# A change to a kernel

A Trainium2 kernel in raw Bass. Each change is traced through the code before it is run; then its result is given, and at the end why.

## The inputs

From the reference program:

~~~python
D_MODEL = 1024
BATCH = 1
SEQ = 1024
DEPTH = 1
ATT_HEADS = 8
ATT_HEAD_DIM = 64
ATT_WIDTH = ATT_HEADS * ATT_HEAD_DIM
Q_BLOCK = 128
FORGET_BIAS_CENTER = 2.0
GM_GROUPS = 4
GM_GROUP_DIM = 128
GM_WIDTH = GM_GROUPS * GM_GROUP_DIM
GM_CHUNK = 128
PEER_HEADS = 8
PEER_KEY_DIM = 256
PEER_HALF = PEER_KEY_DIM // 2
N_KEYS = 128
N_EXPERTS = N_KEYS * N_KEYS
PEER_TOPK = 16
PEER_TOK_BLOCK = 128
IN_COLS = 3 * ATT_WIDTH + ATT_HEADS + 2 * GM_WIDTH + 2 * D_MODEL
SPLIT_POINTS = (ATT_WIDTH, 2 * ATT_WIDTH, 3 * ATT_WIDTH, 3 * ATT_WIDTH + ATT_HEADS,
                3 * ATT_WIDTH + ATT_HEADS + 2 * GM_WIDTH,
                3 * ATT_WIDTH + ATT_HEADS + 2 * GM_WIDTH + D_MODEL)
EPS = 1e-6
kernel_name = "fox_gmlp_peer_adaln_hybrid"
_drawn_inputs = setup_inputs
def setup_inputs(seed: int = 0) -> dict:
    key = jax.random.key(seed)
    ks = jax.random.split(key, 20)
    nrm = jax.random.normal
    L, D = DEPTH, D_MODEL
    return {
        "x": nrm(ks[0], (BATCH, SEQ, D), jnp.float32),
        "c": nrm(ks[1], (BATCH, D), jnp.float32),
        "w_mod": nrm(ks[2], (L, D, 6 * D), jnp.float32) * (0.5 * D ** -0.5),
        "b_mod": nrm(ks[3], (L, 6 * D), jnp.float32) * 0.02,
        "norm1_g": 1.0 + 0.05 * nrm(ks[4], (L, D), jnp.float32),
        "w_in": nrm(ks[5], (L, D, IN_COLS), jnp.float32) * D ** -0.5,
        "b_forget": FORGET_BIAS_CENTER + 0.5 * nrm(ks[6], (L, ATT_HEADS), jnp.float32),
        "ln_v_g": 1.0 + 0.05 * nrm(ks[7], (L, GM_WIDTH), jnp.float32),
        "w_spatial": nrm(ks[8], (L, GM_GROUPS, GM_CHUNK, GM_CHUNK), jnp.float32) * GM_CHUNK ** -0.5,
        "b_spatial": 1.0 + 0.1 * nrm(ks[9], (L, GM_GROUPS, GM_CHUNK), jnp.float32),
        "w_branch_a": nrm(ks[10], (L, ATT_WIDTH, D), jnp.float32) * ATT_WIDTH ** -0.5,
        "w_branch_b": nrm(ks[11], (L, GM_WIDTH, D), jnp.float32) * GM_WIDTH ** -0.5,
        "w_out": nrm(ks[12], (L, D, D), jnp.float32) * D ** -0.5,
        "norm2_g": 1.0 + 0.05 * nrm(ks[13], (L, D), jnp.float32),
        "w_query": nrm(ks[14], (L, D, PEER_HEADS * PEER_KEY_DIM), jnp.float32) * D ** -0.5,
        "sub_keys": nrm(ks[15], (L, PEER_HEADS, 2, N_KEYS, PEER_HALF), jnp.float32) * PEER_HALF ** -0.5,
        "expert_u": nrm(ks[16], (L, N_EXPERTS, D), jnp.float32) * D ** -0.5,
        "expert_v": nrm(ks[17], (L, N_EXPERTS, D), jnp.float32) * PEER_HEADS ** -0.5,
        "final_g": 1.0 + 0.05 * nrm(ks[18], (D,), jnp.float32),
    }
def setup_inputs(seed=0):
    import zlib
    import numpy as np
    out = dict(_drawn_inputs(seed))
    spreads = {}
    factors = {'b_mod': 3.358,
     'norm1_g': 4.522,
     'b_forget': 2.716,
     'ln_v_g': 8.0,
     'b_spatial': 4.318,
     'norm2_g': 14.066}
    for name, (base, spread) in spreads.items():
        noise = np.random.default_rng([zlib.crc32(name.encode()), seed]).standard_normal(out[name].shape)
        drawn = base * np.exp(spread * noise) if base else spread * noise
        out[name] = __import__('jax').numpy.asarray(drawn.astype(out[name].dtype))
    for name, factor in factors.items():
        out[name] = (out[name] * factor).astype(out[name].dtype)
    return out
~~~

## The kernel

This version passes the check below. Parts that the changes do not touch are left out, as marked.

~~~python
from contextlib import ExitStack
import concourse.bass as bass
from concourse import mybir
F32 = mybir.dt.float32
F32R = mybir.dt.float32r
BF16 = mybir.dt.bfloat16
F16 = mybir.dt.float16
U32 = mybir.dt.uint32
ALU = mybir.AluOpType
ACT = mybir.ActivationFunctionType
AX = mybir.AxisListType
P = 128
D = 1024
SEQ = 1024
KD = D // P
TT = SEQ // P
HALF = 512
NH, DH = 8, 64
AW = NH * DH
GG, GD = 4, 128
GW = GG * GD
PH, TOPK, NKEYS = 8, 16, 128
# ... lines 23 to 25 left out
CW = 256
# ... lines 27 to 31 left out
DENSE = SEQ - GATHERED * P
HD = DENSE // 2
# ... lines 34 to 39 left out
class Core:
    def __init__(self, nc, ctx):
        self.nc, self.ctx, self.kept = nc, ctx, KEEP
        self.early, self.early_sems = ExitStack(), []
        self.second, self.second_sems = ExitStack(), []
        self.psum = ctx.enter_context(nc.psum_tensor("psum", [P, 8, HALF], F32))
        self.bank = [self.psum[:, n, :] for n in range(8)]
# ... lines 47 to 74 left out
    def at(self, name, kb, shape, dt=F32):
# ... lines 76 to 79 left out
    if n - start == 1:
        yield start
    else:
        with eng.Fori(start, n) as i:
            yield i
class Halves:
    def __init__(self, core, name, kb_hi, kb_lo, shape):
        self.hi = core.at(name + "_hi", kb_hi, shape, F32R)
        self.lo = core.at(name + "_lo", kb_lo, shape, F32R)
def passes(w, x):
    return ((w.lo, x.hi), (w.hi, x.lo), (w.hi, x.hi))
class WeightRing:
    def __init__(self, core, tag, raw, hi, lo, cw=CW, free=4, lasting=False):
        self.FREE = free
        self.raw = [core.at(f"{tag}_raw{s}", raw[s], [P, KD, cw]) for s in range(2)]
        self.halves = [Halves(core, f"{tag}_w{s}", hi[s], lo[s], [P, KD, cw]) for s in range(2)]
        self.loaded = core.sems(f"{tag}_loaded", 2, lasting)
        self.hi_done = core.sems(f"{tag}_hi_done", 2, lasting)
        self.lo_done = core.sems(f"{tag}_lo_done", 2, lasting)
        self.products = core.sem(f"{tag}_products", lasting)
        self.evicted = core.sem(f"{tag}_evicted", lasting)
    def load(self, sp, s, i, parts, ahead=False):
# ... lines 102 to 104 left out
        for k, src in parts:
            n = src.shape[0] // P
            sp.dma_start(self.raw[s][:, k:k + n, :], src.rearrange("(k p) n -> p k n", p=P)).then_inc(self.loaded[s], 16)
    def split_hi(self, nc, act, s, i, unit, parts=1):
        act.wait_ge(self.loaded[s], (i + 1) * 16 * parts)
        act.wait_ge(self.products, unit + 1)
        nc.scalar.activation(self.halves[s].hi[:], self.raw[s][:], ACT.Copy).then_inc(self.hi_done[s], 1)
    def split_lo(self, unit_of, eng, s, i, unit):
        eng.wait_ge(self.hi_done[s], i + 2)
        eng.wait_ge(self.products, unit + 1)
        unit_of.tensor_tensor(self.halves[s].lo[:], self.raw[s][:], self.halves[s].hi[:].bitcast(F32),
# ... lines 116 to 121 left out
    def channels_unit(self, nc, pe, bank, s, nb, x, half, unit, kbs=range(KD), xk=0):
        self.unit(nc, pe, bank[:], unit, [
            (w[:, k, nb * P:(nb + 1) * P], v[:, k + xk, half * HALF:(half + 1) * HALF])
            for w, v in passes(self.halves[s], x) for k in kbs])
    def tokens_unit(self, nc, pe, bank, s, x, t, unit):
        self.unit(nc, pe, bank[:, 0:CW], unit, [
            (v[:, k, t * P:(t + 1) * P], w[:, k, :]) for w, v in passes(self.halves[s], x) for k in range(KD)])
    def unit(self, nc, pe, out, unit, operands):
        pe.wait_ge(self.evicted, unit + 1)
        for n, (lhsT, rhs) in enumerate(operands):
            last = nc.tensor.matmul(out, lhsT, rhs, start=n == 0, stop=n == len(operands) - 1)
        last.then_inc(self.products, 1)
def split(nc, hi, lo, src):
    nc.vector.tensor_copy(hi, src)
    nc.vector.drain()
    return nc.vector.tensor_tensor(lo, src, hi.bitcast(F32), ALU.subtract)
def finish_mod(nc, dve, t, columns, a, b, g, first, end, scale, shift):
    cols = slice(first * KD, end * KD)
# ... lines 140 to 145 left out
class Norm:
    def __init__(self, core, tag, xs, kb_xn, kb_squares, kb_tmp, kb_sums):
        self.xs, self.xn = xs, core.at(f"{tag}_xn", kb_xn, [P, TT, D])
        self.squares = core.at(f"{tag}_squares", kb_squares, [P, D])
        self.tmp = [core.at(f"{tag}_tmp{k}", kb_tmp + 2 * k, [P, HALF]) for k in range(4)]
        self.ss, self.root, self.rstd = (core.at(f"{tag}_s{k}", kb_sums + k / 8, [P, TT]) for k in range(3))
        self.ss_done, self.ms_done, self.root_done, self.xn_done, self.turned, self.affine, self.halved, self.saved = (
            core.sem(f"{tag}_{n}") for n in ("ss_done", "ms_done", "root_done", "xn_done", "turned", "affine", "halved", "saved"))
# ... lines 154 to 171 left out
class Begin:
    def __init__(self, nc, core, t, ring, sk, w_query, sub_keys, h):
        self.nc, self.core, self.t, self.ring, self.sk, self.w_query, self.sub_keys, self.h = nc, core, t, ring, sk, w_query, sub_keys, h
        self.sk_t = core.at("rt_sk_t", 144, [P, 2 * PH, NKEYS])
        self.sk_in, self.sk_turned, self.sc_copied = (core.sem(f"rt_{n}", RETRIEVE) for n in ("sk_in", "sk_turned", "sc_copied"))
    def sync(self, sp):
        self.ring.load(sp, 0, 0, [(0, self.w_query[0, :, 0:CW])], ahead=True)
# ... lines 179 to 194 left out
    def split_hi(self, act):
        for s in range(2):
            act.sem_inc(self.ring.hi_done[s], 1)
        act.sem_inc(self.ring.evicted, 2)
# ... lines 199 to 206 left out
class Middle:
    U = 8
    NC = D // CW
    def __init__(self, nc, core, t, x, w_a, w_b, w_out, y, yb_hi, yb_lo, m, h2, x2_dram, begin):
        self.nc, self.core, self.t, self.begin = nc, core, t, begin
        self.x, self.w_a, self.w_b, self.w_out, self.x2_dram = x, w_a, w_b, w_out, x2_dram
# ... lines 213 to 220 stand in the diff
        self.xs = [core.at(f"ro_xs{k}", 64 + 4 * k, [P, D]) for k in range(3)]
        self.xn = [core.at(f"ro_xn{k}", 76 + 4 * k, [P, D]) for k in range(2)]
        self.g1, self.scaled, self.squares = (core.at(f"ro_{n}", 84 + 4 * k, [P, D]) for k, n in enumerate(("g1", "scaled", "squares")))
        self.tmp = [core.at(f"ro_tmp{k}", 184 + 4 * k, [P, KD, P]) for k in range(2)]
        self.ss, self.root, self.rstd = (core.at(f"ro_s{k}", 192 + k / 8, [P, TT]) for k in range(3))
        self.loaded, self.hi_done, self.lo_done = core.sems("mg_loaded", 2), core.sem("mg_hi_done"), core.sem("mg_lo_done")
        self.products, self.evicted = core.sem("mg_products"), core.sem("mg_evicted")
        self.gate_in, self.gate_used = core.sems("mg_gate_in", 2), core.sem("mg_gate_used")
        self.out_loaded, self.out_hi = core.sems("ro_loaded", 2), core.sem("ro_hi")
        self.first_out_lo, self.next_out_lo = core.sem("ro_first_lo"), core.sem("ro_next_lo")
        self.out_products, self.tile_read, self.g_in = core.sem("ro_products"), core.sem("ro_tile_read"), core.sem("ro_g_in")
        self.x_in, self.x2_stored = core.sems("ro_x_in", 3), core.sems("ro_x2_stored", 3)
# ... lines 233 to 240 stand in the diff
            sp.wait_ge(self.hi_done, c - 1)
            sp.wait_ge(self.lo_done, c - 1)
        for n, w in enumerate((self.w_a, self.w_b)):
            sp.dma_start(self.raw[c % 2][:, 4 * n:4 * n + 4, :], w[0, :, cols].rearrange("(k p) n -> p k n", p=P)).then_inc(
                self.loaded[c % 2], 16)
    def load_gates(self, sp, c, b):
        n = 2 * c + b
        if n >= 2:
            sp.wait_ge(self.gate_used, 2 * (n - 1))
        sp.dma_start(self.gate[b][:], self.gates[c * CW + b * P:c * CW + (b + 1) * P]).then_inc(self.gate_in[b], 16)
    def load_out(self, sp, c):
        if c < 2:
            sp.wait_ge(self.hi_done, c + 3)
            sp.wait_ge(self.lo_done, c + 3)
# ... lines 255 to 261 stand in the diff
        if tile >= 3:
            sp.wait_ge(self.x2_stored[k], tile // 3 * 16)
            sp.wait_ge(self.xn_done, tile - 2)
        sp.dma_start(self.xs[k][:], self.x[tile * P:(tile + 1) * P, :]).then_inc(self.x_in[k], 16)
    def sync(self, sp):
        for c in range(1, self.NC):
# ... lines 268 to 270 left out
                self.load_gates(sp, c, b)
        self.load_out(sp, 0)
        self.load_out(sp, 1)
        sp.wait_ge(self.products, self.U * self.NC)
        sp.dma_start(self.g1[:], self.t.gate_rows[0:1, :].to_broadcast([P, D])).then_inc(self.g_in, 16)
        for tile in range(3):
# ... lines 277 to 283 stand in the diff
            sp.wait_ge(self.x2_done, tile + 1)
            sp.dma_start(self.x2_dram[tile * P:(tile + 1) * P, :], self.xs[k][:]).then_inc(self.x2_stored[k], 16)
            if 1 <= tile <= TT - 3:
                self.load_x(sp, tile + 2)
    def sync_end(self, sp):
        for k in range(3):
            sp.wait_ge(self.x2_stored[k], len(range(k, TT, 3)) * 16)
    def split_hi(self, act, c):
        act.wait_ge(self.loaded[c % 2], (c // 2 + 1) * 32)
        if c >= 2:
            act.wait_ge(self.products, self.U * (c - 1))
        self.nc.scalar.activation(self.halves[c % 2].hi[:], self.raw[c % 2][:], ACT.Copy).then_inc(self.hi_done, 1)
    def split_lo(self, eng, unit_of, c):
        eng.wait_ge(self.hi_done, c + 1)
        if c >= 2:
            eng.wait_ge(self.products, self.U * (c - 1))
        unit_of.tensor_tensor(self.halves[c % 2].lo[:], self.raw[c % 2][:], self.halves[c % 2].hi[:].bitcast(F32),
                              ALU.subtract).then_inc(self.lo_done, 1)
    def split_out_hi(self, act, c):
        act.wait_ge(self.out_loaded[c % 2], (c // 2 + 1) * 16)
        act.wait_ge(self.products, self.U * (3 if c == 0 else 4))
        self.nc.scalar.activation(self.out_halves[c].hi[:], self.raw[c % 2][:], ACT.Copy).then_inc(self.out_hi, 1)
    def split_out_lo(self, eng, unit_of, c):
        eng.wait_ge(self.out_hi, c + 1)
        unit_of.tensor_tensor(self.out_halves[c].lo[:], self.raw[c % 2][:], self.out_halves[c].hi[:].bitcast(F32),
# ... lines 309 to 311 left out
    def scalar(self, act):
        nc, t = self.nc, self.t
        for c in range(2, self.NC):
            self.split_hi(act, c)
        for c in range(self.NC):
# ... lines 317 to 344 left out
    def vector(self, dve):
        nc = self.nc
        for n in range(self.U * self.NC):
            c, j = n // self.U, n % self.U
            b, half, side = j // 4, j // 2 % 2, j % 2
            to, k = slice(half * HALF, (half + 1) * HALF), 2 * (j // 2 % 2)
            dve.wait_ge(self.products, n + 1)
            dve.wait_ge(self.gate_in[b], (c + 1) * 16)
            nc.vector.tensor_tensor(self.part[k + side][:], self.core.bank[j % 4], self.gate[b][:, side, to],
# ... lines 354 to 363 stand in the diff
            ps = self.core.psum[:, 2 * (tile % 2):2 * (tile % 2) + 2, :].rearrange("p b n -> p (b n)")
            dve.wait_ge(self.out_products, self.tile_end[tile])
            nc.vector.tensor_tensor(self.scaled[:], ps, self.g1[:], ALU.mult).then_inc(self.tile_read, 1)
            dve.drain()
            dve.wait_ge(self.x_in[tile % 3], (tile // 3 + 1) * 16)
            nc.vector.tensor_tensor(self.xs[tile % 3][:], self.xs[tile % 3][:], self.scaled[:], ALU.add).then_inc(self.x2_done, 1)
        def normed(tile):
            at = slice(tile, tile + 1)
# ... lines 372 to 379 left out
        def halve(tile):
            cols = slice(tile * P, (tile + 1) * P)
            dve.wait_ge(self.affine, tile + 1)
            split(nc, self.h2.hi[:, :, cols], self.h2.lo[:, :, cols], self.tmp[tile % 2][:]).then_inc(self.halved, 1)
# ... lines 384 to 396 left out
    def tensor(self, pe):
        nc = self.nc
        for n in range(self.U * self.NC):
            c, j = n // self.U, n % self.U
            b, half, side = j // 4, j // 2 % 2, j % 2
            tokens, w = slice(half * HALF, (half + 1) * HALF), self.halves[c % 2]
# ... lines 403 to 405 left out
            if n >= 4:
                pe.wait_ge(self.evicted, n - 3)
            out = self.core.bank[j % 4]
            if side:
                out = out.rearrange("p (c t) -> p c t", c=4)
                hi = [self.yb_hi[:, k, tokens].rearrange("p (c t) -> p c t", c=4) for k in range(4)]
                lo = [self.yb_lo[:, half * 4:half * 4 + 4, k * GD:(k + 1) * GD] for k in range(4)]
            else:
                hi, lo = [self.y.hi[:, k, tokens] for k in range(4)], [self.y.lo[:, k, tokens] for k in range(4)]
            ops = [(a[:, 4 * side + k, b * P:(b + 1) * P], v[k]) for a, v in ((w.lo, hi), (w.hi, lo), (w.hi, hi)) for k in range(4)]
            for i, (lhsT, rhs) in enumerate(ops):
                last = nc.tensor.matmul(out, lhsT, rhs, start=i == 0, stop=i == len(ops) - 1)
            last.then_inc(self.products, 1)
        def turn(tile):
            pe.wait_ge(self.xn_done, tile + 1)
            if tile >= 2:
                pe.wait_ge(self.affine, tile - 1)
            for k in range(KD):
# ... lines 424 to 445 stand in the diff
        pe.wait_ge(self.halved, TT // 2)
        self.begin.query(pe, 0)
        pe.wait_ge(self.tile_read, TT)
        for n in range(2):
            self.begin.turn(pe, n)
# ... lines 451 to 454 left out
    def gpsimd(self, pool):
        for c in range(2, self.NC):
            self.split_lo(pool, self.nc.gpsimd, c)
        self.split_out_lo(pool, self.nc.gpsimd, 0)
def front(nc, core, t, x, c_in, b_mod, norm1_g, norm2_g, ln_v_g, b_forget, norm, ring, ring_g, w_in, w_mod, w_spatial, b_spatial,
          h, u_t, gv, v, yb_hi, yb_lo, y, middle, retrieve_ahead):
    staged = [core.at(f"pj_staged{k}", 160 + 2 * k, [P, HALF]) for k in range(4)]
    wm = [core.at(f"gm_wm{s}", 168 + 8 * s, [P, KD, CW]) for s in range(2)]
    column_sum = [core.at(f"gm_column_sum{s}", 184 + s, [P, CW]) for s in range(2)]
# ... lines 464 to 473 left out
    pr_sum = core.at("pr_sum", 101, [P, HALF + CW])
    pr_row = core.at("pr_row", 104, [1, 2 * HALF + CW])
# ... lines 476 to 478 left out
    PIECES = [(0, HALF), (HALF, D), (D, D + HALF), (D + HALF, 2 * D - CW), (2 * D - CW, 2 * D)]
# ... lines 480 to 488 left out
    turned, var_done, root_done, wt_done, vn_done, mixed, read = (
        core.sem(f"gm_{n}") for n in ("turned", "var_done", "root_done", "wt_done", "vn_done", "mixed", "read"))
# ... lines 491 to 495 left out
    slots = [(kind, col + CW * c, c, per) for kind, col, n, per in groups for c in range(n)]
    first = [sum(slot[3] for slot in slots[:n]) for n in range(len(slots) + 1)]
    at_slot = {kind: [n for n, slot in enumerate(slots) if slot[0] == kind][-1] for kind, _, _, _ in groups}
    GV, F, V, LAST = at_slot["gv"], at_slot["f"], at_slot["v"], len(slots) - 1
    TILES = 4 * D // CW
# ... lines 501 to 505 left out
    q, k_hi, k_lo = ([core.at(f"at_{n}{s}", 168 + 12 * s + 4 * c, [P, SEQ], F32R) for s in range(2)]
                     for c, n in enumerate(("q", "k_hi", "k_lo")))
# ... lines 508 to 517 left out
    def place(u):
# ... lines 519 to 529 left out
    with nc.Block() as block:
        @block.sync
        def _(sp):
            def load_mod(m):
                if m >= 2:
                    sp.wait_ge(multiplied, m - 1)
                sp.dma_start(wm[m % 2][:], w_mod[0, :, 2 * D + m * CW:2 * D + (m + 1) * CW].rearrange(
# ... lines 537 to 544 left out
            for m, (lo, hi) in enumerate(PIECES):
                if m == 3:
                    ring.load(sp, 0, 0, [(0, w_in[0, :, slots[0][1]:slots[0][1] + CW])], ahead=True)
                sp.dma_start(pr_wm[:, :, lo:hi], w_mod[0, :, lo:hi].rearrange("(k p) n -> p k n", p=P)).then_inc(pr_wm_in[m], 16)
            ring.load(sp, 1, 0, [(0, w_in[0, :, slots[1][1]:slots[1][1] + CW])], ahead=True)
# ... lines 550 to 554 left out
            for n in range(2, len(slots)):
                ring.load(sp, n % 2, n // 2, [(0, w_in[0, :, slots[n][1]:slots[n][1] + CW])])
# ... lines 557 to 561 left out
            def load_gate(n):
# ... lines 563 to 566 left out
                sp.dma_start(ring_g.raw[n % 2][:], w_in[0, :, col:col + P].rearrange("(k p) n -> p k n", p=P)).then_inc(
                    ring_g.loaded[n % 2], 16)
            def load_head(hd):
                s = hd % 2
                wait(sp, scored, (hd - 1) * TT)
                for part in range(2):
                    rows_at = slice(part * DH, (part + 1) * DH)
                    sp.dma_start(q[s][rows_at, :].bitcast(F32), t.qk_dram[part, hd * DH:(hd + 1) * DH, :]).then_inc(q_in[s], 16)
                    for half, k_half in enumerate((k_hi, k_lo)):
# ... lines 576 to 614 left out
        def _(dve):
# ... lines 616 to 625 left out
            def mod_piece(m, col):
                lo, hi = PIECES[m]
                to = pr_sum[:, col:col + hi - lo]
                dve.wait_ge(pr_wm_in[m], 16)
                nc.vector.tensor_scalar(to, pr_wm[:, 0, lo:hi], t.silu_c[:, 0:1], None, ALU.mult)
                for k in range(1, KD):
                    dve.drain()
                    last = nc.vector.scalar_tensor_tensor(out=to, in0=pr_wm[:, k, lo:hi], scalar=t.silu_c[:, k:k + 1], in1=to,
# ... lines 634 to 641 left out
            for n, (k, half) in enumerate(norm_units):
                dve.wait_ge(norm.affine, n + 1)
                split(nc, h.hi[:, k, half * HALF:(half + 1) * HALF], h.lo[:, k, half * HALF:(half + 1) * HALF],
                      norm.tmp[n % 4][:]).then_inc(norm.halved, 1)
            ring.split_lo(nc.vector, dve, 1, 0, free_at(1))
            def mod_tile(m):
# ... lines 648 to 650 left out
                to = column_sum[m % 2][:]
                nc.vector.tensor_scalar(to, wm[m % 2][:, 0, :], t.silu_c[:, 0:1], None, ALU.mult)
                for k in range(1, KD):
                    dve.drain()
                    last = nc.vector.scalar_tensor_tensor(out=to, in0=wm[m % 2][:, k, :], scalar=t.silu_c[:, k:k + 1], in1=to,
                                                          op0=ALU.mult, op1=ALU.add)
                last.then_inc(multiplied, 1)
            def variances():
                dve.wait_ge(ring.evicted, first[GV + 1] + ring.FREE)
# ... lines 660 to 669 left out
            def normed_gv():
# ... lines 671 to 676 left out
                dve.wait_ge(ring.evicted, first[F + 1] + ring.FREE)
# ... lines 678 to 688 left out
            def gating(n):
# ... lines 690 to 693 left out
                to = slice(half * HALF, (half + 1) * HALF)
# ... lines 695 to 699 left out
                nc.vector.tensor_tensor(flat, flat, u_t[:, g, to], ALU.mult)
                dve.drain()
                nc.vector.tensor_copy(yb_hi[:, g, to], flat)
                dve.drain()
                nc.vector.tensor_tensor(yb_lo[:, half * 4:half * 4 + 4, g * GD:(g + 1) * GD], x,
                                        yb_hi[:, g, to].bitcast(F32).rearrange("p (c t) -> p c t", c=4), ALU.subtract)
            def lower_qk(n, j):
# ... lines 707 to 709 left out
                nc.vector.tensor_tensor(staged_r[2 + use % 2][:], core.bank[(first[n] + j) % 4], staged_r[use % 2][:].bitcast(F32),
                                        ALU.subtract).then_inc(ring.evicted, 1)
# ... lines 712 to 741 left out
            def shift(u):
                hd, s, qt = place(u)
# ... lines 744 to 757 left out
            def copy_late(u):
                hd, s, qt = place(u)
# ... lines 760 to 765 left out
            def divide(u):
                hd, s, qt = place(u)
# ... lines 768 to 782 left out
            for n in range(8):
                to = slice((n % 2) * HALF, (n % 2 + 1) * HALF)
                dve.wait_ge(y_hi, 2 * n + 1)
                nc.vector.tensor_tensor(y.lo[:, n // 2, to], core.bank[n % 4], y.hi[:, n // 2, to].bitcast(F32),
# ... lines 787 to 790 left out
        def _(pe):
# ... lines 792 to 797 left out
            for m in BY_ROW:
                lo, hi = PIECES[m]
                pe.wait_ge(pr_wm_in[m], 16)
                for k in range(KD):
                    last = nc.tensor.matmul(core.bank[2 + m // 2][0:1, 0:hi - lo], t.silu_c[:, k:k + 1], pr_wm[:, k, lo:hi],
                                            start=k == 0, stop=k == KD - 1)
                last.then_inc(row_product, 1)
            for n, (m, col) in enumerate(BY_ROW.items()):
                pe.wait_ge(row_done, n + 1)
                lo, hi = PIECES[m]
                for b in range((hi - lo) // P):
                    at = lo // P + b
                    nc.tensor.transpose(core.bank[1][:, at:at + 1], pr_row[0:1, col + b * P:col + (b + 1) * P], t.ident[0:1, 0:1])
            for n, (m, col) in enumerate(BY_COLUMN.items()):
# ... lines 812 to 828 left out
            def column_sums(m):
                pe.wait_ge(multiplied, m + 1)
                for b in range(CW // P):
                    at = m * CW // P + b
# ... lines 833 to 843 left out
            for n, (kind, col, c, per) in enumerate(slots):
                ring.ready(pe, n % 2, n // 2)
                for j in range(per):
# ... lines 847 to 851 left out
                    elif kind == "f":
# ... lines 853 to 871 left out
            def gate_half(step):
                n, unit, part = step // 4, step // 2, step % 2
                if part == 0:
# ... lines 875 to 878 left out
                    pe.wait_ge(ring_g.evicted, unit + 1)
                half = unit % 2
                ops = [(w[:, kb, :], hh[:, kb, half * HALF:(half + 1) * HALF])
                       for w, hh in passes(ring_g.halves[n % 2], h) for kb in range(KD)]
                for m in range(part * 12, part * 12 + 12):
                    last = nc.tensor.matmul(core.bank[7], ops[m][0], ops[m][1], start=m == 0, stop=m == len(ops) - 1)
                if part:
                    last.then_inc(ring_g.products, 1)
            def score(u):
                hd, s, qt = place(u)
# ... lines 889 to 891 left out
                if u == 0:
                    pe.wait_ge(ring.evicted, first[LAST + 1] + ring.FREE)
# ... lines 894 to 903 left out
            def turn_prob(u):
                hd, s, qt = place(u)
# ... lines 906 to 914 left out
            def weigh(u):
                hd, s, qt = place(u)
# ... lines 917 to 925 left out
            for g, part in enumerate((2, 5)):
                last = nc.tensor.transpose(core.bank[4][0:KD, g * P:(g + 1) * P],
                                           t.mod[:, part * KD:(part + 1) * KD], t.ident[:])
# ... lines 929 to 949 left out
        def _(act):
            for s in range(2):
                act.sem_inc(ring.hi_done[s], 1)
            act.sem_inc(ring.evicted, 4)
            for s in range(2):
                act.sem_inc(ring_g.hi_done[s], 1)
            act.sem_inc(ring_g.evicted, 1)
# ... lines 957 to 962 left out
            for n, (m, col) in enumerate(BY_ROW.items()):
# ... lines 964 to 967 left out
                lo, hi = PIECES[m]
                nc.scalar.activation(pr_row[0:1, col:col + hi - lo], core.bank[2 + m // 2][0:1, 0:hi - lo], ACT.Copy)
                act.drain().then_inc(row_done, 1)
            act.wait_ge(a_ready, 1)
            for n, (k, half) in enumerate(norm_units):
# ... lines 973 to 978 left out
            for n, (kind, col, c, per) in enumerate(slots):
# ... lines 980 to 984 left out
                for j in range(per):
# ... lines 986 to 988 left out
                    if kind == "gv":
                        ins = nc.scalar.activation(gv[:, j, c * CW:(c + 1) * CW], bank[:, 0:CW], ACT.Gelu_apprx_tanh)
                    elif kind == "v":
                        ins = nc.scalar.activation(v[:, j, c * CW:(c + 1) * CW], bank[:, 0:CW], ACT.Copy)
                    elif kind == "u":
                        ins = nc.scalar.activation(u_t[:, 2 * c + j % 2, (j // 2) * HALF:(j // 2 + 1) * HALF],
                                                   bank[:], ACT.Gelu_apprx_tanh)
                    elif kind == "f":
                        ins = nc.scalar.activation(z[0:NH, j * HALF:(j + 1) * HALF], bank[0:NH, :], ACT.Identity,
                                                   bias=t.b_forget[0:NH, 0:1])
                    else:
                        use = 4 * c + j
                        wait(act, stored[use % 2], 16 * (use // 2))
                        if use >= 2:
                            act.wait_ge(ring.evicted, at - 1 + ring.FREE)
                        nc.scalar.activation(staged_r[use % 2][:], bank[:], ACT.Copy).then_inc(qk_hi, 1)
                    if kind != "qk":
                        ins.then_inc(ring.evicted, 1)
# ... lines 1007 to 1016 left out
            def evict_gate(r):
                act.wait_ge(ring_g.products, ring_g.produced(r))
                act.wait_ge(stored[r % 4], 16 * (QK_USES + r // 4))
                if r < 2:
                    act.wait_ge(ring.evicted, first[LAST + 1] + ring.FREE)
                nc.scalar.activation(staged[r % 4][:], core.bank[7], ACT.Sigmoid).then_inc(ring_g.evicted, 1)
            def exp(u):
                hd, s, qt = place(u)
# ... lines 1025 to 1029 left out
            def copy(u):
                hd, s, qt = place(u)
# ... lines 1032 to 1050 left out
            for n in range(8):
                to = slice((n % 2) * HALF, (n % 2 + 1) * HALF)
# ... lines 1053 to 1055 left out
                nc.scalar.activation(y.hi[:, n // 2, to], core.bank[n % 4], ACT.Copy).then_inc(y_hi, 1)
# ... lines 1057 to 1060 left out
        def _(pool):
# ... lines 1062 to 1073 left out
            for use in range(2 * QK_USES):
                c, j = use // 4, use % 4
                rows_at = slice(c * CW + (j % 2) * P, c * CW + (j % 2 + 1) * P)
                pool.wait_ge(qk_hi, use + 1)
                pool.dma_start(t.qk_dram[0, rows_at, (j // 2) * HALF:(j // 2 + 1) * HALF], staged_r[use % 2][:].bitcast(F32)).then_inc(stored[use % 2], 16)
                pool.wait_ge(ring.evicted, first[QK + c] + j + 1 + ring.FREE)
                pool.dma_start(t.qk_dram[1, rows_at, (j // 2) * HALF:(j // 2 + 1) * HALF],
                               staged_r[2 + use % 2][:].bitcast(F32)).then_inc(stored[2 + use % 2], 16)
            for r in range(2 * GATE_SLOTS):
                pool.wait_ge(ring_g.evicted, r + 1 + ring_g.FREE)
# ... lines 1084 to 1086 left out
class Ahead:
# ... lines 1088 to 1092 left out
    def __init__(self, nc, core, t, expert_u, expert_u_t, h):
        self.nc, self.core, self.t, self.h = nc, core, t, h
        self.u_columns = expert_u_t
        self.u_rows = expert_u[0].rearrange("(i j) d -> j i d", j=NKEYS)
        self.dram = core.dram("ahead_dram", [self.BLOCKS, P, 2, HD])
        self.un_in, self.stored = core.sems("ah_un_in", 2, True), core.sems("ah_stored", 2, True)
        self.turned, self.hi_out, self.left, self.lo_out, self.hidden, self.gelued = (
            core.sem(f"ah_{n}", True) for n in ("turned", "hi_out", "left", "lo_out", "hidden", "gelued"))
        self.raised, self.lowered = core.sem("ah_raised", RETRIEVE), core.sem("ah_lowered", RETRIEVE)
    def place_heads(self):
        at = self.core.at
# ... lines 1104 to 1109 left out
        at = self.core.at
# ... lines 1111 to 1149 left out
    def hide(self, pe, n, m, half):
# ... lines 1151 to 1155 left out
        to = slice(half * HD, (half + 1) * HD)
        ops = [(a[:, k, :], b[:, k, to]) for a, b in ((self.ut_lo[m], self.h.hi), (self.ut_hi[m], self.h.lo), (self.ut_hi[m], self.h.hi))
# ... lines 1158 to 1183 left out
def retrieve(nc, core, t, ring, begin, w_query, h, pick_i, pick_j, gate, ahead, h_rows):
# ... lines 1185 to 1195 left out
    best, place = core.at("rt_best", 199, [P, TT, TOPK]), core.at("rt_place", 199.5, [P, TT, TOPK], U32)
# ... lines 1197 to 1210 left out
    U = 4
    JOBS, FIRST_JOB = ahead.IN_HEADS, ahead.FIRST
    with nc.Block() as block:
# ... lines 1214 to 1280 left out
        def _(pe):
# ... lines 1282 to 1284 left out
            def scores(h, half):
                pe.wait_ge(q_copied, h * U + 2 * half + 2)
                for m in range(2 * half, 2 * half + 2):
                    pe.wait_ge(sc_copied, 4 + h * U + m - 1)
# ... lines 1289 to 1326 left out
        def _(act):
# ... lines 1328 to 1342 left out
            def queries(d, j):
                act.wait_ge(ring.products, ring.produced(d * U + j))
                nc.scalar.activation(q[:, j % 2, j // 2 * HALF:(j // 2 + 1) * HALF], core.bank[j % 2], ACT.Copy)
                act.drain().then_inc(q_copied, 1)
                act.sem_inc(ring.evicted, 1)
            def score(d, half):
                if d >= 2 and half == 0:
                    act.wait_ge(searched, d - 1)
                for m in range(2 * half, 2 * half + 2):
                    act.wait_ge(scored, d * U + m + 1)
# ... lines 1353 to 1395 left out
        def _(dve):
# ... lines 1397 to 1411 left out
            def search(h, s, parts=1):
                for part in range(parts):
                    dve.wait_ge(sc_copied, h * 4 + (4 + 4 // parts * (part + 1)))
# ... lines 1415 to 1508 left out
class Scatter:
    G = 16
    def __init__(self, nc, core, t, ahead):
        self.nc, self.core, self.t, self.ahead = nc, core, t, ahead
        G, B = self.G, t.WB
        self.NG, self.GROUPS, self.TILES = B // G, DENSE // G, DENSE // B
        self.JOBS = ahead.BLOCKS - ahead.HEADS
        assert 3 * self.JOBS <= self.GROUPS
        self.it, self.jt = core.at("sc_it", 172, [P, SEQ], F16), core.at("sc_jt", 174, [P, SEQ], F16)
        self.gp = [core.at(f"sc_g{k}", 176 + 2 * k, [P, SEQ], F16) for k in range(2)]
        self.iota = core.at("sc_iota", 196, [P, NKEYS, 2], F16)
        places = [*range(140, 172, 4)]
        self.hot_j = [core.at(f"sc_hj{s}", places.pop(), [P, G // 2, NKEYS, 2], F16) for s in range(2)]
        self.hot_i, hot_g0, hot_g1 = ([core.at(f"sc_{n}{s}", places.pop(), [P, G // 2, NKEYS, 2], F16) for s in range(2)]
                                      for n in ("hi", "hg", "hl"))
        self.hot_g = [hot_g0, hot_g1]
        self.w = [core.at(f"sc_w{s}", 64 - 64 * s, [P, NKEYS, B]) for s in range(2)]
        self.copied, self.hot_dve, self.placed, self.evicted = (core.sem(f"sc_{n}") for n in ("copied", "hot_dve", "placed", "evicted"))
        self.stored, self.first_stored = core.sems("sc_stored", 2), core.sem("sc_first_stored")
        self.FIRST_STEPS = 4
    GATE_SCALE = 2.0 ** 15
    def prepare(self, pick_i, pick_j, gate, g_row, g_gate):
        nc, core, t = self.nc, self.core, self.t
# ... lines 1532 to 1583 left out
    def tensor(self, pe, then):
# ... lines 1585 to 1588 left out
        for g in range(self.GROUPS):
            pe.wait_ge(self.hot_dve, g + 1)
            for q in range(self.G // 4):
                if g >= 1:
                    pe.wait_ge(self.evicted, 4 * (g - 1) + q + 1)
# ... lines 1594 to 1611 left out
    def scalar(self, act, then):
# ... lines 1613 to 1615 left out
        for g in range(self.GROUPS):
# ... lines 1617 to 1620 left out
            for q in range(self.G // 4):
                act.wait_ge(self.copied, 4 * g + q + 1)
                b0 = (g % self.NG) * self.G + q * 4
                self.nc.scalar.activation(self.w[s][:, :, b0:b0 + 4], self.core.bank[4 + q].rearrange("p (t j) -> p j t", t=4), ACT.Copy,
                                          scale=1.0 / self.GATE_SCALE).then_inc(self.evicted, 1)
# ... lines 1626 to 1630 left out
            if g == self.GROUPS - 1:
                act.wait_ge(self.evicted, 4 * self.GROUPS)
# ... lines 1633 to 1643 left out
    def sync(self, sp, then):
# ... lines 1645 to 1647 left out
        for g in range(self.GROUPS):
# ... lines 1649 to 1653 left out
            if g % self.NG == self.NG - 1 and tile < self.TILES - 1:
                sp.wait_ge(self.evicted, 4 * (g + 1))
# ... lines 1656 to 1660 left out
def experts(nc, core, t, expert_u, expert_u_t, expert_v, h, h_rows, acc, g_row, g_gate, ahead, scatter, end):
# ... lines 1662 to 1665 left out
    KEPT = NKEPT // 2
# ... lines 1667 to 1733 left out
    def load_u(sp, i, j, first=False):
# ... lines 1735 to 1747 left out
    def load_pre(sp, i, second=False):
# ... lines 1749 to 1758 left out
    with nc.Block() as block:
# ... lines 1760 to 1793 left out
        def _(pool):
            u_all, v_all = expert_u[0], expert_v[0]
            def gather(all_rows, to, s, col, done):
                nc.gpsimd.indirect_dma_start(to[:], None, all_rows, bass.IndirectOffsetOnAxis(row[s][:, col:col + 1], 0)).then_inc(done, 16)
# ... lines 1798 to 1825 left out
        def _(pe):
# ... lines 1827 to 1829 left out
            def hide(n, bank):
                e, half = n // 2, n % 2
                ops = [(ut(a, e, k), b[:, k, half * HD:(half + 1) * HD])
# ... lines 1833 to 1836 left out
            def share(s, tt, out, kept, v):
                ops = [(a[s if e < 2 else 1][e % 2][:, tt * P:(tt + 1) * P], b(e))
# ... lines 1839 to 1901 left out
        def _(act):
# ... lines 1903 to 1943 left out
            def gelu_dots(c, part):
                act.wait_ge(dotted, c * 2 + (part + 1))
                to = slice(3 * part, 3 * part + 3)
                nc.scalar.activation(act_dot[:, to], dot[:, to], ACT.Gelu_apprx_tanh).then_inc(dot_gelued, 1)
# ... lines 1948 to 2009 left out
        def _(dve):
# ... lines 2011 to 2016 left out
            def split_u(i, j, e):
                dve.wait_ge(u_hi, blocks_before(i, j, e + 1 + PRIME))
                nc.vector.tensor_tensor(ut_block(h.lo, e), un[:, e], ut_block(h.hi, e).bitcast(F32), ALU.subtract).then_inc(u_lo, 1)
            def split_v(c):
                dve.wait_ge(v_hi, c + (1 + PRIME))
                nc.vector.tensor_tensor(vh.lo[:], vn[:], vh.hi[:].bitcast(F32), ALU.subtract).then_inc(v_lo, 1)
# ... lines 2023 to 2028 left out
            def row_add(c, k):
# ... lines 2030 to 2033 left out
                to = acc[:, DENSE // P + k % 3, :]
# ... lines 2035 to 2037 left out
            def lower(i, j, n, first=False):
                e, to = n // 2, slice(n % 2 * HD, (n % 2 + 1) * HD)
# ... lines 2040 to 2059 left out
            def shares(i, j, banks, splitting=0, part=None):
                c = i * PERIOD + j
                def add(n):
                    to = acc[:, KEPT + n, j % 2 * HALF:(j % 2 + 1) * HALF]
                    dve.wait_ge(summed, c * NU + (n + 1 + PRIME))
                    nc.vector.tensor_tensor(to, core.bank[banks[n]], to, ALU.add).then_inc(added, 1)
# ... lines 2066 to 2085 left out
            dve.wait_ge(scatter.evicted, 4 * scatter.GROUPS)
# ... lines 2087 to 2136 left out
            nc.vector.tensor_tensor(h.lo[:, 0:2, :], v_flat(vn), h.hi[:, 0:2, :].bitcast(F32), ALU.subtract).then_inc(v_lo, 1)
            shares(NI, 2, share_banks(2))
            def add_last(n):
                to = acc[:, KEPT + n, HALF:D]
                dve.wait_ge(summed, (NSTEP - 1) * NU + (n + 1 + PRIME))
                nc.vector.tensor_tensor(to, core.bank[share_banks(PERIOD - 1)[n]], to, ALU.add).then_inc(added, 1)
            end.vector(dve, add_last)
class Finish:
# ... lines 2145 to 2147 left out
    def __init__(self, nc, core, t, final_g, acc, out):
        self.nc, self.core, self.t, self.final_g, self.acc, self.out = nc, core, t, final_g, acc, out
        self.xs = [core.at(f"fi_xs{n}", kb, [P, size, D]) for n, (kb, size) in enumerate(((40, 6), (104, 2)))]
        self.g2, self.fg = core.at("fi_g2", 112, [P, D]), core.at("fi_fg", 116, [P, D])
        self.squares = core.at("fi_squares", 120, [P, D])
        self.ss, self.root, self.inv = (core.at(f"fi_s{k}", 124 + k / 8, [P, TT]) for k in range(3))
        self.x_in, self.g_in = core.sems("fi_x_in", len(self.LOADS) - 1), core.sems("fi_g_in", 2)
        self.summed, self.squared, self.averaged, self.rooted, self.normed, self.stored = (
            core.sem(f"fi_{n}") for n in ("summed", "squared", "averaged", "rooted", "normed", "stored"))
# ... lines 2157 to 2170 left out
    def vector(self, dve, add_last):
        nc, acc = self.nc, self.acc
        def total(k):
# ... lines 2174 to 2179 left out
            dve.wait_ge(self.x_in[max(n for n, at in enumerate(self.LOADS) if at <= k)], 16)
# ... lines 2181 to 2214 left out
        core = Core(nc, ctx)
# ... lines 2216 to 2268 left out
def kernel(**inputs):
# ... lines 2270 to 2280 left out
    args["expert_u_t"] = nc.dram_tensor("in_expert_u_t", (NKEYS // 2, P, 2, D), F32, kind="ExternalInput").ap()
# ... lines 2282 to 2285 left out
~~~

## The check

Each version is built for the chip and then run in the instruction-level simulator with its race detector on. The run must end, and the outputs must be finite and agree with the reference within bounds. A version can fail by a data race, a semaphore race, a deadlock, NaN or inf, wrong values, a read of memory that it has not written, or a refusal by the build. The simulator fills memory that was never written with NaN and refuses most reads of bytes that still belong to an earlier tile. The race detector takes semaphore waits and drains, with what follows from them, as order. Queue order serves between TensorE's matmuls and transposes, except in the row-tile case below; on another engine it does not order a compute instruction's write after an earlier compute instruction's read, whatever the distance. It also counts as data races, when nothing orders them, two engines on one PSUM bank and 32-partition quadrant, reads included; two matmuls from different row tiles of one tiling mode into one bank and quadrant; and two Pool instructions in which different Q7 cores both read or both write the same 16 partitions, the cores being counted from each operand's start partition. A wait on an engine's compute instruction covers its earlier compute instructions. Most reads of SBUF or PSUM bytes last written under another tensor's name are refused, padding included.

## Change 1, to the kernel above

~~~diff
--- before.py
+++ after.py
@@ -213,8 +213,9 @@
         self.y, self.yb_hi, self.yb_lo, self.m, self.h2 = y, yb_hi, yb_lo, m, h2
         self.raw = [core.at(f"mg_raw{s}", 168 + 8 * s, [P, KD, CW]) for s in range(2)]
         self.halves = [Halves(core, f"mg_w{s}", 136 - 8 * s, 152 - 8 * s, [P, KD, CW]) for s in range(2)]
-        places = ((136, 152), (128, 144), (0, 8), (16, 24))
+        places = ((136, 152), (128, 144), (0, 16), (8, 24))
         self.out_halves = [Halves(core, f"ro_w{c}", *places[c], [P, KD, CW]) for c in range(self.NC)]
+        self.out_pairs = [Halves(core, f"ro_pair{k}", *place, [P, 2, KD, CW]) for k, place in enumerate(((128, 144), (0, 16)))]
         self.gate = [core.at(f"mg_gate{b}", 184 + 8 * b, [P, 2, SEQ]) for b in range(2)]
         self.part = [core.at(f"mg_part{k}", 160 + 2 * k, [P, HALF]) for k in range(4)]
         self.gates = t.gate_dram.rearrange("(a n) t -> n a t", a=2)
@@ -233,8 +234,10 @@
         self.x2_done, self.squared, self.averaged, self.rooted, self.xn_done, self.turned, self.affine, self.halved = (
             core.sem(f"ro_{n}") for n in ("x2_done", "squared", "averaged", "rooted", "xn_done", "turned", "affine", "halved"))
         self.order = [(c, tile) for c in range(self.NC) for tile in range(2)] + [
-            (c, tile) for tile in range(2, TT) for c in range(self.NC)]
+            (k, tile) for tile in range(2, TT) for k in range(2)]
         self.tile_end = [max(n for n, (_, tl) in enumerate(self.order) if tl == tile) + 1 for tile in range(TT)]
+    def out_columns(self, c):
+        return (1, 0, 2, 3)[c]
     def load_merge(self, sp, c):
         cols = slice(c * CW, (c + 1) * CW)
         if c >= 2:
@@ -255,7 +258,8 @@
         else:
             sp.wait_ge(self.out_hi, c - 1)
             self.out_lo_ready(sp, c - 2)
-        sp.dma_start(self.raw[c % 2][:], self.w_out[0, :, c * CW:(c + 1) * CW].rearrange("(k p) n -> p k n", p=P)).then_inc(
+        at = self.out_columns(c) * CW
+        sp.dma_start(self.raw[c % 2][:], self.w_out[0, :, at:at + CW].rearrange("(k p) n -> p k n", p=P)).then_inc(
             self.out_loaded[c % 2], 16)
     def load_x(self, sp, tile):
         k = tile % 3
@@ -277,7 +281,7 @@
             self.load_x(sp, tile)
         self.load_out(sp, 2)
         self.load_out(sp, 3)
-        sp.wait_ge(self.gate_used, 2 * 2 * self.NC + 1)
+        sp.wait_ge(self.gate_used, 2 * 2 * self.NC)
         self.begin.sync(sp)
         for tile in range(TT):
             k = tile % 3
@@ -354,10 +358,9 @@
                                     ALU.mult).then_inc(self.evicted, 1)
             if side:
                 dve.drain()
-                nc.vector.tensor_tensor(self.part[k][:], self.part[k][:], self.part[k + 1][:], ALU.add).then_inc(self.gate_used, 1)
-                dve.drain()
-                split(nc, self.m.hi[:, 2 * c + b, to], self.m.lo[:, 2 * c + b, to], self.part[k][:])
-        dve.drain().then_inc(self.gate_used, 1)
+                nc.vector.tensor_tensor(self.part[k][:], self.part[k][:], self.part[k + 1][:], ALU.add)
+                dve.drain()
+                split(nc, self.m.hi[:, 2 * c + b, to], self.m.lo[:, 2 * c + b, to], self.part[k][:]).then_inc(self.gate_used, 1)
         for c in range(1, self.NC):
             self.split_out_lo(dve, nc.vector, c)
         def add_up(tile):
@@ -424,22 +427,28 @@
                 last = nc.tensor.transpose(self.core.bank[4 + 2 * (tile % 2) + k // 4][:, (k % 4) * P:(k % 4 + 1) * P],
                                            self.xn[tile % 2][:, k * P:(k + 1) * P], self.t.ident[:])
             last.then_inc(self.turned, 1)
-        pe.wait_ge(self.evicted, self.U * self.NC)
-        pe.wait_ge(self.gate_used, 2 * 2 * self.NC + 1)
+        pe.wait_ge(self.gate_used, 2 * 2 * self.NC - 1)
         self.begin.prime_tensor(pe)
         for n, (c, tile) in enumerate(self.order):
+            tokens = slice(tile * P, (tile + 1) * P)
             if n < 2 * self.NC:
                 pe.wait_ge(self.out_hi, c + 1)
                 self.out_lo_ready(pe, c)
-            elif c == 0:
-                pe.wait_ge(self.tile_read, tile - 1)
-            w = self.out_halves[c]
-            out = self.core.bank[2 * (tile % 2) + c // 2][:, (c % 2) * CW:(c % 2 + 1) * CW]
-            ops = [(v[:, k, tile * P:(tile + 1) * P], a[:, k, :]) for a, v in passes(w, self.m) for k in range(KD)]
+                b, side = 2 * tile + c // 2, self.out_columns(c) % 2
+                pe.wait_ge(self.evicted, self.U * self.NC - 3 + b)
+                out = self.core.bank[b][:, side * CW:(side + 1) * CW]
+                ops = [(v[:, k, tokens], a[:, k, :]) for a, v in passes(self.out_halves[c], self.m) for k in range(KD)]
+            else:
+                if c == 0:
+                    pe.wait_ge(self.tile_read, tile - 1)
+                if tile == TT // 2:
+                    pe.wait_ge(self.gate_used, 2 * 2 * self.NC)
+                out = self.core.bank[2 * (tile % 2) + c].rearrange("p (a n) -> p a n", a=2)
+                ops = [(v[:, k, tokens], a[:, :, k, :]) for a, v in passes(self.out_pairs[c], self.m) for k in range(KD)]
             for i, (lhsT, rhs) in enumerate(ops):
                 last = nc.tensor.matmul(out, lhsT, rhs, start=i == 0, stop=i == len(ops) - 1)
             last.then_inc(self.out_products, 1)
-            if c == self.NC - 1 and tile >= 2:
+            if c == 1 and tile >= 2:
                 for k in ((0, 1) if tile == 2 else (tile - 1,)):
                     turn(k)
         pe.wait_ge(self.tile_read, TT - 1)
~~~

### Trace

1. Hunks, with NC = 4, U = 8, TT = 8, CW = 256.
- Hunk 1: `places` moves chunks 2 and 3 to (0, 16) and (8, 24). New tensors `ro_pair0` at (128, 144) and `ro_pair1` at (0, 16), shape [P, 2, KD, CW], F32R.
- Hunk 2: `order` has two units per tile for tiles 2 to 7; `tile_end` follows; new `out_columns` = (1, 0, 2, 3).
- Hunk 3: `load_out` takes its `w_out` columns through `out_columns`.
- Hunk 4: SP's wait on `gate_used` goes from 17 to 16.
- Hunk 5: the `gate_used` increment moves from the add to the last instruction of `split`; the closing drain increment is removed.
- Hunk 6: PE drops the waits `evicted` 32 and `gate_used` 17 and gains `gate_used` 15, a per-bank `evicted` wait, and `gate_used` 16 at tile 4. Tiles 2 to 7 read `out_pairs` into whole banks. The `turn` condition becomes `c == 1`.

2. Layout. A [P, 8, 256] fp32 tile is 8 KiB per partition, a pair 16 KiB.
- `ro_pair0_hi` covers 128 to 144: index 0 is `ro_w1_hi` (128), index 1 is `ro_w0_hi` (136).
- `ro_pair0_lo` covers 144 to 160: `ro_w1_lo` (144), then `ro_w0_lo` (152).
- Chunk 1 now loads columns 0:256 and chunk 0 columns 256:512, so pair 0 holds columns 0:512 in order.
- `ro_pair1_hi` covers 0 to 16: `ro_w2_hi`, `ro_w3_hi`. `ro_pair1_lo` covers 16 to 32: `ro_w2_lo`, `ro_w3_lo`. These are columns 512:1024 in order.
- The region 0 to 32 KiB was already taken by chunks 2 and 3, so space does not grow.

3. Banks for tiles 0 and 1. Does each chunk land on its own columns? `b, side = 2 * tile + c // 2, self.out_columns(c) % 2`. For tile 0: c = 0 gives bank 0 side 1 (columns 256:512), c = 1 bank 0 side 0, c = 2 bank 1 side 0, c = 3 bank 1 side 1. Tile 1 uses banks 2 and 3 alike. `add_up` reads banks `2 * (tile % 2)` and the next as 1024 columns, which matches. The two groups in one bank run one after the other; the Trainium skill, "PSUM — Partial Sum Buffer", states that a first matmul clears written-bits and not data, so the finished half survives.

4. `gate_used` counts. The DVE loop runs n = 0 to 31 with one increment per odd n, so 16 in all, and SP's wait for 16 is met. `load_gates` waits `2 * (n - 1)`: n = 2 (c = 1, b = 0) waits 2, the splits of DVE trips 1 and 3, which follow all four reads of `gate[0]` for c = 0. n = 7 waits 12, trip 23, the last reader of `gate[1]` for c = 2. A wait on a DVE instruction covers its earlier ones, so the later increment orders more than before. Is there a cycle? Trips 1 and 3 need `gate_in[0]` at 16 and `products` up to 4, neither of which waits on `gate_used`; none forms here.

5. `part` reuse. Trip n = 4 writes `part[0]`, read by the split of trip 1. The drains of trip 3 stand between them. Trip 5 writes `part[1]`, read by the add of trip 1, followed by `dve.drain()`. Those drains are all kept.

6. Is `m` complete when PE reads it? Increment 15 is trip n = 29: j = 5, b = 1, half 0, c = 3, writing `m[:, 7, 0:512]`. All half-0 columns of `m` for k = 0 to 7 are written by then. Tiles 0 to 3 read tokens 0 to 511 only. Increment 16 is trip 31, `m[:, 7, 512:1024]`, and `if tile == TT // 2: pe.wait_ge(self.gate_used, 2 * 2 * self.NC)` stands ahead of tile 4's first matmul. Closed.

7. Bank reuse after the merge. `pe.wait_ge(self.evicted, self.U * self.NC - 3 + b)` is 29 + b. Trip 28 + b reads bank (4 + b) % 4 = b and is increment 29 + b, provided `evicted` starts at 0; the kept wait `n - 3` for n ≥ 4 agrees with that. So bank 3 waits for 32, and each bank is free before its first write. The body of `prime_tensor`, which now runs after `gate_used` 15 only, is left out.

8. The removed `dve.drain().then_inc(self.gate_used, 1)`. The next DVE instructions are `split_out_lo` for c = 1 to 3. For c = 1 it writes `ro_w1_lo` at 144, over `mg_w1_lo`, read by PE. It waits `out_hi` 2, and `split_out_hi` waits `products` 32 for c ≥ 1, so the order follows through ACT. Chunks 2 and 3 write 16 to 32 KiB behind the same chain. `scaled` at 88 KiB and `xs` at 64 KiB are written after a wait on `out_products`, which follows `gate_used` 15 and, for tile 0, `evicted` 30; whether `part` or `gate` bytes overlap them is settled by address: 160 to 168 and 184 to 200, disjoint. `tmp` at 184 overlaps `gate[0]`; its writer lines are left out.

9. `order` and turns. There are 8 + 12 = 20 units. `tile_end` = 7, 8, 10, 12, 14, 16, 18, 20. Unit 8 is (0, tile 2) and waits `tile_read` 1, the read of banks 0 and 1 by `add_up(0)`. Tile 7 waits 6, tile 5's read of banks 2 and 3. `c == 1 and tile >= 2` fires at the last unit of each tile, turning 0 and 1 at tile 2, then 2 to 6, as before. In the first eight units tile is below 2, so it does not fire early.

10. Operand legality. `a[:, :, k, :]` is [P, 2, 256] with an outer step of 2048 elements inside the partition row, 512 moving columns. The output is one bank viewed as [P, 2, 256], 512 fp32 values. The Trainium skill, "TensorE: Matmul & The Clock Gate", allows 512 moving columns, so the form fits.

11. Who writes the bytes of `out_pairs`, under that name? `Halves` calls `core.at(name + "_hi", ...)` and `core.at(name + "_lo", ...)`, so `ro_pair0_hi`, `ro_pair0_lo`, `ro_pair1_hi`, `ro_pair1_lo` are tensors with names of their own. The writers are `split_out_hi`, `activation(self.out_halves[c].hi[:], ...)`, and `split_out_lo`, `tensor_tensor(self.out_halves[c].lo[:], ...)`, both under `ro_w{c}`. The diff adds no write to `out_pairs`. The first read is unit n = 8, first pass `(w.lo, x.hi)`, k = 0: `ro_pair0_lo[:, :, 0, :]` at 144 and 152 KiB, last written as `ro_w1_lo` and `ro_w0_lo`. The timing is sound, since units 0 to 7 waited on `out_hi` and `out_lo_ready` for every chunk. The name is not: the check refuses most reads of bytes last written under another tensor's name. The body of `at` is left out, but its printed signature takes the name, and each call passes a new one.

12. Weighing. Counts, banks, column order and waits close in steps 2 to 10, with `prime_tensor` and the `tmp` writer unseen. The values would be right on the bytes alone. The read in step 11 happens on every schedule, at the first matmul of tile 2, and nothing printed fails before it. The forecast is a refused read of `ro_pair0_lo`, whose bytes belong to `ro_w1_lo` and `ro_w0_lo`.

Verdict before the run: it reads memory that it has not written, or goes out of bounds (chance of passing: 10 in 100).

### Result

The version read memory that it had not written, or went out of bounds.

~~~text
RuntimeError: Attempt to read data for sbuf tensor ro_pair0_lo_122 (id: 79) accessed memory that's potentially conflicting with
  - ro_w0_lo_114 (line 76, 
~~~

## Trying a fix

Step 11 found this: the message refuses the read of ro_pair0_lo over bytes of ro_w0_lo, before its text is cut. A repair must let `split_out_hi`, `split_out_lo` and the first eight units use slices of `out_pairs`, one name for writer and reader; this also mends ro_pair0_hi and ro_pair1.

~~~diff
--- before.py
+++ after.py
@@ -214,6 +214,4 @@
         self.raw = [core.at(f"mg_raw{s}", 168 + 8 * s, [P, KD, CW]) for s in range(2)]
         self.halves = [Halves(core, f"mg_w{s}", 136 - 8 * s, 152 - 8 * s, [P, KD, CW]) for s in range(2)]
-        places = ((136, 152), (128, 144), (0, 16), (8, 24))
-        self.out_halves = [Halves(core, f"ro_w{c}", *places[c], [P, KD, CW]) for c in range(self.NC)]
         self.out_pairs = [Halves(core, f"ro_pair{k}", *place, [P, 2, KD, CW]) for k, place in enumerate(((128, 144), (0, 16)))]
         self.gate = [core.at(f"mg_gate{b}", 184 + 8 * b, [P, 2, SEQ]) for b in range(2)]
@@ -307,8 +305,10 @@
         act.wait_ge(self.out_loaded[c % 2], (c // 2 + 1) * 16)
         act.wait_ge(self.products, self.U * (3 if c == 0 else 4))
-        self.nc.scalar.activation(self.out_halves[c].hi[:], self.raw[c % 2][:], ACT.Copy).then_inc(self.out_hi, 1)
+        pair, side = self.out_pairs[c // 2], self.out_columns(c) % 2
+        self.nc.scalar.activation(pair.hi[:, side, :, :], self.raw[c % 2][:], ACT.Copy).then_inc(self.out_hi, 1)
     def split_out_lo(self, eng, unit_of, c):
         eng.wait_ge(self.out_hi, c + 1)
-        unit_of.tensor_tensor(self.out_halves[c].lo[:], self.raw[c % 2][:], self.out_halves[c].hi[:].bitcast(F32),
+        pair, side = self.out_pairs[c // 2], self.out_columns(c) % 2
+        unit_of.tensor_tensor(pair.lo[:, side, :, :], self.raw[c % 2][:], pair.hi[:, side, :, :].bitcast(F32),
                               ALU.subtract).then_inc(self.first_out_lo if c == 0 else self.next_out_lo, 1)
     def out_lo_ready(self, eng, c):
@@ -438,5 +438,5 @@
                 pe.wait_ge(self.evicted, self.U * self.NC - 3 + b)
                 out = self.core.bank[b][:, side * CW:(side + 1) * CW]
-                ops = [(v[:, k, tokens], a[:, k, :]) for a, v in passes(self.out_halves[c], self.m) for k in range(KD)]
+                ops = [(v[:, k, tokens], a[:, side, k, :]) for a, v in passes(self.out_pairs[c // 2], self.m) for k in range(KD)]
             else:
                 if c == 0:
~~~

Chunks 0 to 3 become pair 0 index 1, pair 0 index 0, pair 1 index 0 and pair 1 index 1, at 136/152, 128/144, 0/16 and 8/24 KiB as before. Bytes, counts and waits stay, and every write now carries the pair's name. The remaining risk is a left-out line that still names `out_halves`, or a fault in `prime_tensor` that the refused read hid; both weigh less than the closed fault. Chance of passing: 84 in 100.

The patched version passed the check.

The run confirms that the simulator accepts the version once writers and readers share the pair tensors' names, and that no left-out line needed `out_halves`. It was not run on a chip. The patch only quiets the check: places, waits and instruction order stay as in the failing version. Nothing of the change is given up, and the dropped waits passed only together, so no hunk is proven alone. The printed lines show no further place to mend.

## Why change 1 failed

The deciding rule comes from the check: it refuses most reads of bytes last written under another tensor's name, this matmul's among them, whatever the timing. Before the change every matmul of `order` read `self.out_halves[c]`, the same tensors that `split_out_hi` and `split_out_lo` wrote. By the code, only the checker objects: units 0 to 7 wait for all four chunks before unit 8, so the bytes would likely be right on a chip (not run).

The trace in hindsight. Step 11 decided it, and it holds. Step 8 understated one count without harm: `tile_end[0]` is 7, so the wait for tile 0 also covers unit 5 (c = 2, tile 1, bank 3), which waits on `evicted` 32, not only 30. Step 8 is also too broad on `xs`: not every write of `xs` follows a wait on `out_products`. The first three loads by `load_x` write `xs` earlier, behind SP's wait for `products` 32; the disjoint addresses keep them off `part` and `gate`. Step 11 rested on the left-out body of `at`; the message bears out that each call makes a tensor of its own name. Steps 7 and 8 left `prime_tensor` and the writer of `tmp` unseen; the patched version keeps the same waits and passed, which settles those doubts for the simulator.

To carry over. When a change adds a tensor at the addresses of existing ones to read them in a wider shape, find the last write of those bytes before each read and the tensor that it names. If that is not the tensor of the read, the check refuses most such reads, even where the order and the values are right.
